# A change to a kernel

A Trainium2 kernel in raw Bass. Each change is traced through the code before it is run; then its result is given, and at the end why.

## The inputs

From the reference program:

~~~python
D_MODEL = 1024
BATCH = 1
SEQ = 256
DEPTH = 1
D_MIX = 2 * D_MODEL
ATTN_WIDTH = D_MIX // 2
SB_HEAD_DIM = 64
SB_HEADS = ATTN_WIDTH // SB_HEAD_DIM
SB_BLOCK = 128
SSD_WIDTH = D_MIX - ATTN_WIDTH
SSD_HEAD_DIM = 64
SSD_HEADS = SSD_WIDTH // SSD_HEAD_DIM
SSD_GROUPS = 2
SSD_STATE = 128
SSD_CONV_K = 4
SSD_CHUNK = 128
SSD_CONV_CH = SSD_WIDTH + 2 * SSD_GROUPS * SSD_STATE
IN_SPLITS = (ATTN_WIDTH, ATTN_WIDTH, ATTN_WIDTH, SSD_WIDTH, SSD_WIDTH,
             SSD_GROUPS * SSD_STATE, SSD_GROUPS * SSD_STATE, SSD_HEADS)
D_IN = sum(IN_SPLITS)
MEM_LEN = 256
XA_HEADS = 4
XA_HEAD_DIM = D_MODEL // XA_HEADS
D_FF = 2816
EPS = 1e-6
D_CONV = 512
CONV_GROUPS = 8
CONV_WIDTH = 3
HG_HEADS = 4
HG_KD = 128
HG_VD = 128
D_HG = HG_HEADS * HG_KD
D_MIX_2 = D_CONV + D_HG
D_IN_2 = 3 * D_CONV + 4 * D_HG
CHUNK = 32
PEER_HEADS = 8
N_KEYS = 128
N_EXPERTS = N_KEYS * N_KEYS
D_QUERY = 256
HALF_Q = D_QUERY // 2
PEER_TOPK = 16
TOKEN_BLOCK = 128
_drawn_inputs = setup_inputs
def setup_inputs(seed=0):
    out = dict(first_inputs(seed))
    for name, value in second_inputs(seed + 1).items():
        if name != "x":
            out[name + "_2"] = value
    return out
def setup_inputs(seed=0):
    import zlib
    import numpy as np
    out = dict(_drawn_inputs(seed))
    spreads = {}
    factors = {'ffn1_post_g': 3.427,
     'conv_b': 2.771,
     'ssd_norm_g': 3.692,
     'attn_norm_g': 3.743,
     'mix_post_g': 2.876,
     'xa_pre_g': 3.299,
     'xa_post_g': 3.294,
     'ffn2_pre_g': 11.729,
     'ffn2_post_g': 20.773,
     'norm_mix_2': 3.147,
     'conv_gain_2': 45.72,
     'hg_lb_logits_2': 8.0,
     'hg_gain_2': 22.562,
     'norm_ffn_2': 31.027,
     'norm_f_2': 7.709}
    for name, (base, spread) in spreads.items():
        noise = np.random.default_rng([zlib.crc32(name.encode()), seed]).standard_normal(out[name].shape)
        drawn = base * np.exp(spread * noise) if base else spread * noise
        out[name] = __import__('jax').numpy.asarray(drawn.astype(out[name].dtype))
    for name, factor in factors.items():
        out[name] = (out[name] * factor).astype(out[name].dtype)
    return out
~~~

## The kernel

This version passes the check below. Parts that the changes do not touch are left out, as marked.

~~~python
from contextlib import ExitStack
import numpy as np
import concourse.bass as bass
from concourse import mybir
F32 = mybir.dt.float32
F32R = mybir.dt.float32r
U32 = mybir.dt.uint32
ACT = mybir.ActivationFunctionType
ALU = mybir.AluOpType
AX_X = mybir.AxisListType.X
P = 128
SEQ = 256
TT = SEQ // P
D = 1024
# ... lines 15 to 19 left out
BLK = 1024
SLOTS = 4
PB = 4
KB = 1024
# ... lines 24 to 30 stand in the diff
    BASE[_name] = N_BLOCKS
    N_BLOCKS += _n
EVAC, N_EVAC = {}, 0
for _name, _n in (("kv0", 1), ("w_in", 11), ("kv1", 1), ("kv2", 1), ("kv3", 1), ("xa_q", 2), ("w_in_2", 7), ("peer_q", 4)):
    EVAC[_name] = N_EVAC
    N_EVAC += _n
POST_AT = [BASE["kv0"], BASE["kv3"], BASE["ffn2_up"], BASE["w_in_2"], N_BLOCKS]
GAIN_COL = {"mem": 0, "ffn1": 8, "mix": 16, "xa": 24, "ffn2": 32, "mix2": 40, "peer": 48,
# ... lines 39 to 50 stand in the diff
    def __init__(self, engine, semaphore):
        self.engine, self.semaphore, self.count = engine, semaphore, 0
        self.dyn, self.scale = None, 1
    def __call__(self, instruction):
        self.count += 1
        instruction.then_inc(self.semaphore, 1)
        self.engine.wait_ge(self.semaphore, at(self.count, self.dyn, self.scale))
    def enter(self, dyn, each):
        self.dyn, self.scale, self.began = dyn, each, self.count
    def leave(self, times):
        assert self.count - self.began == self.scale
# ... lines 62 to 68 stand in the diff
        return nc.alloc_sbuf_tensor_at(name, shape, dt, offset=B0 + int(kb * KB))
    def sem(name):
        return ctx.enter_context(nc.semaphore(name))
    PS = ctx.enter_context(nc.psum_tensor("ps", [P, 4096], F32))
    PAIR = [PS[:, 0:1024], PS[:, 1024:2048]]
    ACC = PS[:, 2048:4096].rearrange("p (t n) -> p t n", t=TT)
# ... lines 75 to 83 left out
    TMP = sb("tmp", [P, TT, D], 81)
    ROWG = sb("row_gain", [P, D], 89)
    COLS = sb("cols", [P, N_COLS], 93)
    STAT = sb("stat", [P, 64], 93.75)
# ... lines 88 to 99 left out
    BEFORE = sb("before", [P, P], 95.5)
# ... lines 101 to 132 left out
    ST2 = sb("hg_states", [P, 7, 4, P], 189)
    GROUP64 = sb("group64", [P, P], 203)
    IN_CHUNK = sb("in_chunk", [P, P], 203.5)
# ... lines 136 to 162 stand in the diff
    SS = sb("ssd_small", [P, 16, 32], 202.5)
    FUTURE = sb("future", [P, P], 204.5)
    CV = sb("conv_out", [P, 12, SEQ], 157)
    XSN = sb("xs_tokens", [P, TT, D], 169)
    AU = sb("adt_upto", [P, 16, P], 113)
    LM = sb("decay", [P, 16, P], 121)
    XD = sb("xs_dt", [P, TT, D], 193)
# ... lines 170 to 181 left out
    loaded = [sem(f"loaded{i}") for i in range(SLOTS)]
    w_high, w_split, w_used = sem("w_high_done"), sem("w_split_done"), sem("w_used")
    const_in, x_in, mem_in, row_in = sem("const_in"), sem("x_in"), sem("mem_in"), sem("row_in")
    out_done = sem("out_done")
# ... lines 186 to 214 left out
    kv_ps, s_ok = sem("kv_psum"), sem("states_ok")
    keys_in, iota_ok, injected = sem("keys_in"), sem("iota_ok"), sem("residual_in_psum")
    ks_ps, ks_sb, hot_one, hot_ok, hot_used = (
# ... lines 218 to 228 stand in the diff
    @block.sync
    def _(sp):
        sp.dma_start(H[:], x.rearrange("(t p) d -> p t d", p=P)).then_inc(x_in, 16)
        sp.dma_start(COLS[:], cols).then_inc(const_in, 16)
        sp.dma_start(RING[:, 0, :], stream[0]).then_inc(loaded[0], 16)
        sp.dma_start(MEM[:], mem.rearrange("(t p) d -> p t d", p=P)).then_inc(mem_in, 16)
        for n in range(1, SLOTS):
            sp.dma_start(RING[:, n, :], stream[n]).then_inc(loaded[n], 16)
        sp.dma_start(WDT[:], w_dt).then_inc(small_in, 16)
        sp.dma_start(SMALL[:], small_row[0].partition_broadcast(P)).then_inc(small_in, 16)
        def load(n, dyn=None):
# ... lines 240 to 279 stand in the diff
        pool.memset(IDENT[:], 0.0).then_inc(ident_zero, 1)
        pool.wait_ge(ident_zero, 1)
        pool.affine_select(out=IDENT[:], in_=IDENT[:], compare_op=ALU.not_equal, fill=1.0, base=0,
                           pattern=[[-1, P]], channel_multiplier=1).then_inc(ident_ok, 1)
        pool.dma_start(ROWG[:], rows[0].partition_broadcast(P)).then_inc(row_in, 16)
# ... lines 285 to 293 left out
        def row_gain(k):
            pool.wait_ge(h_done, 2 * k)
            pool.dma_start(ROWG[:], rows[k].partition_broadcast(P)).then_inc(row_in, 16)
# ... lines 297 to 299 left out
        def ssd():
            pool.wait_ge(dt_d, 3)
            for tt in range(TT):
# ... lines 303 to 306 left out
                pool.tensor_tensor(AU[:], SS[:, 12, tt * 16:tt * 16 + 16].unsqueeze(2).to_broadcast([P, 16, P]),
                                   UPTO[:].unsqueeze(1).to_broadcast([P, 16, P]), ALU.mult).then_inc(au_ok, 1)
# ... lines 309 to 335 left out
        pool.dma_start(KEYS[:], keys).then_inc(keys_in, 16)
        pool.iota(IOTA[:], pattern=[[1, P]], base=0, channel_multiplier=0,
                  allow_small_or_imprecise_dtypes=True).then_inc(iota_ok, 1)
        pool.wait_ge(iota_ok, 1)
        for tt in range(TT):
            for p in range(2):
                pool.wait_ge(hot_one, 2 * tt + p + 1)
# ... lines 343 to 375 stand in the diff
        def split(n0, count, dyn=None):
            for n in range(n0, n0 + count):
                act.wait_ge(loaded[n % SLOTS], at(16 * (n // SLOTS + 1), dyn, 16 // SLOTS))
                if dyn is not None or n >= SLOTS:
                    act.wait_ge(w_used, at(n - SLOTS + 1, dyn))
                act.activation(WH[:, n % SLOTS, :], RING[:, n % SLOTS, :], ACT.Copy).then_inc(w_high, 1)
        def split_run(n0, count):
# ... lines 383 to 389 left out
        def prenorm(k, src, gain, high=XTH, k0=0, groups=1, updates=None, between=None):
            w = D // groups
            def squares(tt):
                if updates is not None:
                    act.wait_ge(h_done, updates + tt + 1)
                for g in range(groups):
                    n = tt * groups + g
                    act.activation(XN[:, tt, g * w:g * w + w], src[:, tt, g * w:g * w + w], ACT.Square,
                                   accum_out=STAT[:, n:n + 1]).then_inc(sq_done, 1)
# ... lines 399 to 415 left out
        def evac(stage, dst, n, parity, dyn=None):
            act.wait_ge(w_used, at(BASE[stage] + PB * (n + 1), dyn, PB))
            act.activation(dst(n, dyn)[:, 0:512], PAIR[parity][:, 0:512], ACT.Copy).then_inc(evac_a, 1)
        def ffn_up(stage, f):
            b, e = BASE[stage], f * FFN_PANELS
            def silu(p, parity, dyn=None):
                act.wait_ge(w_used, at(b + PB * (p + 1), dyn, PB))
                if dyn is not None or e + p >= 2:
                    act.wait_ge(hidden_done, at(e + p - 1, dyn))
# ... lines 425 to 427 left out
            def high(p, parity, dyn=None):
                act.wait_ge(ht_ps, at(e + p + 1, dyn))
                act.activation(HTH[:, bass.ds(at(2 * p, dyn, 2), 2), :] if dyn is not None
                               else HTH[:, 2 * p:2 * p + 2, :],
                               ACC[:, 0, 512 * parity:512 * parity + 512].rearrange("p (k t) -> p k t", k=2),
                               ACT.Copy).then_inc(ht_high, 1)
# ... lines 434 to 448 left out
        def post_square(k, scratch=XN):
            for tt in range(TT):
                if tt:
                    act.wait_ge(w_used, POST_AT[k])
                else:
                    act.wait_ge(acc0_done, k + 1 + (k > 3))
                act.activation(scratch[:, tt, :], ACC[:, tt, :], ACT.Square,
                               accum_out=STAT[:, 16 + tt:17 + tt]).then_inc(psq_done, 1)
                act.wait_ge(pinv_done, 2 * k + tt + 1)
                act.activation(STAT[:, 20 + tt:21 + tt], STAT[:, 18 + tt:19 + tt], ACT.Sqrt).then_inc(prs_done, 1)
        def plain(stage, panels, dst, after=()):
# ... lines 460 to 483 left out
        act.activation(WDTH[:], WDT[:], ACT.Copy).then_inc(wdt_high, 1)
# ... lines 485 to 539 left out
        for tt in range(TT):
            act.wait_ge(xs_ps, tt + 1)
            act.activation(XSN[:, tt, 0:512], PS[:, 0:512], ACT.Copy).then_inc(xs_sb, 1)
# ... lines 543 to 549 left out
            if tt == 0:
                act.wait_ge(st_ps, 1)
                act.activation(ST[:], PS[:, 1024:2048], ACT.Copy).then_inc(st_ok, 1)
# ... lines 553 to 561 left out
        for tt in range(TT):
# ... lines 563 to 569 left out
        act.activation(PT[:, 0:4, :], XT_PS[:, 0:4, :], ACT.Copy).then_inc(xp_sb, 1)
        for bank in range(4):
            act.wait_ge(xo_ps, bank + 1)
            act.activation(HTH[:, 2 * bank:2 * bank + 2, :],
                           PS[:, 2048 + bank * 512:2560 + bank * 512].rearrange("p (k t) -> p k t", k=2),
                           ACT.Copy).then_inc(xo_high, 1)
# ... lines 576 to 613 left out
        act.activation(KE[:].rearrange("p t h n -> p (t h n)"), PS[:, 0:1024], ACT.Copy).then_inc(hg_a, 1)
# ... lines 615 to 617 left out
        act.activation(ST2[:, 0, :, :].rearrange("p h n -> p (h n)"), PS[:, 2048:2560], ACT.Copy).then_inc(s_ok, 1)
# ... lines 619 to 621 left out
        act.activation(XTH[:, 0:4, :], Y[:], ACT.Copy).then_inc(c2_a, 1)
# ... lines 623 to 627 left out
        act.activation(STAT[:, 48:56], STAT[:, 40:48], ACT.Sqrt).then_inc(hg_a, 1)
        act.wait_ge(hg_p, 5)
        act.activation(XTH[:, 4:8, :], XT_PS[:, 4:8, :], ACT.Copy, scale=COLS[:, HG_GAIN:HG_GAIN + 1]).then_inc(hg_a, 1)
        act.preload_act_table_set("sqrt_and_others")
        split_run(BASE["w_out_2"] + PB, 8)
        prenorm(8, H, "peer", updates=8)
        plain("peer_q", 4, mixer_dst)
        for tt in range(TT):
# ... lines 636 to 707 stand in the diff
        chain = Chain(dve, dve_chain)
        def split(n0, count, dyn=None):
            for n in range(n0, n0 + count):
                dve.wait_ge(w_high, at(n + 1, dyn))
                dve.tensor_tensor(WL[:, n % SLOTS, :], RING[:, n % SLOTS, :],
                                  WH[:, n % SLOTS, :].bitcast(F32), ALU.subtract).then_inc(w_split, 1)
        def split_run(n0, count):
# ... lines 715 to 721 left out
        def inverse(src, dst, width=D):
            chain(dve.tensor_scalar(dst, src, 1.0 / width, EPS, ALU.mult, ALU.add))
            return dve.reciprocal(dst, dst)
        def first_inverse(k, groups=1):
            dve.wait_ge(sq_done, SQUARES[k] + groups)
            inverse(STAT[:, 0:groups], STAT[:, 4:4 + groups], D // groups).then_inc(inv_done, 1)
        def prenorm(k, src, gain, high=XTH, low=XTL, k0=0, groups=1, between=None, begun=False):
# ... lines 729 to 732 left out
            inverse(STAT[:, groups:n], STAT[:, 4 + groups:4 + n], w).then_inc(inv_done, 1)
# ... lines 734 to 740 left out
            for kt in range(KT):
                dve.wait_ge(xt_high, k * KT + (kt | 1) + 1)
                dve.scalar_tensor_tensor(low[:, k0 + kt, :], XT_PS[:, kt, :],
                                         COLS[:, GAIN_COL[gain] + kt:GAIN_COL[gain] + kt + 1],
                                         high[:, k0 + kt, :].bitcast(F32), ALU.mult, ALU.subtract).then_inc(xt_low, 1)
        def evac(stage, dst, n, parity, dyn=None):
            dve.wait_ge(w_used, at(BASE[stage] + PB * (n + 1), dyn, PB))
            dve.tensor_copy(dst(n, dyn)[:, 512:1024], PAIR[parity][:, 512:1024]).then_inc(evac_d, 1)
        def ffn_up(stage, f):
            b, e = BASE[stage], f * FFN_PANELS
            def hidden(p, parity, dyn=None):
                dve.wait_ge(silu_done, at(e + p + 1, dyn))
                if dyn is not None or e + p >= 2:
                    dve.wait_ge(ht_ps, at(e + p - 1, dyn))
# ... lines 755 to 757 left out
            def low(p, parity, dyn=None):
                dve.wait_ge(ht_high, at(e + p + 1, dyn))
                w = bass.ds(at(2 * p, dyn, 2), 2) if dyn is not None else slice(2 * p, 2 * p + 2)
                dve.tensor_tensor(HTL[:, w, :],
                                  ACC[:, 0, 512 * parity:512 * parity + 512].rearrange("p (k t) -> p k t", k=2),
                                  HTH[:, w, :].bitcast(F32), ALU.subtract).then_inc(ht_low, 1)
# ... lines 764 to 778 left out
        def post_add(k, factor, norm, block):
            dve.wait_ge(row_in, 16 * (k + 1))
            for tt in range(TT):
                dve.wait_ge(psq_done, 2 * k + tt + 1)
                inverse(STAT[:, 16 + tt:17 + tt], STAT[:, 18 + tt:19 + tt]).then_inc(pinv_done, 1)
                dve.wait_ge(prs_done, 2 * k + tt + 1)
                dve.scalar_tensor_tensor(TMP[:, tt, :], ACC[:, tt, :], STAT[:, 20 + tt:21 + tt],
                                         ROWG[:], ALU.mult, ALU.mult).then_inc(dve_chain, 1)
# ... lines 787 to 794 left out
        def plain(stage, panels, dst, after=()):
# ... lines 796 to 818 left out
        dve.tensor_tensor(WDTL[:], WDT[:], WDTH[:].bitcast(F32), ALU.subtract).then_inc(wdt_ok, 1)
# ... lines 820 to 906 left out
        for tt in range(TT):
            dve.wait_ge(xs_ps, tt + 1)
            dve.tensor_copy(XSN[:, tt, 512:1024], PS[:, 512:1024]).then_inc(xs_sb, 1)
        for tt in range(TT):
# ... lines 911 to 934 left out
        for tt in range(TT):
# ... lines 936 to 939 left out
        for tt in range(TT):
# ... lines 941 to 943 left out
            dve.tensor_tensor(PE_[:, tt, :, :], PE_[:, tt, :, :],
                              STAT[:, 48:56][:, s].unsqueeze(2).to_broadcast([P, 4, SEQ]), ALU.mult).then_inc(xs_norm, 1)
        dve.wait_ge(xp_ps, 2)
        dve.tensor_copy(PT[:, 4:8, :], XT_PS[:, 4:8, :]).then_inc(xp_sb, 1)
        for bank in range(4):
            dve.wait_ge(xo_high, bank + 1)
            k2 = slice(2 * bank, 2 * bank + 2)
            dve.tensor_tensor(HTL[:, k2, :], PS[:, 2048 + bank * 512:2560 + bank * 512].rearrange("p (k t) -> p k t", k=2),
                              HTH[:, k2, :].bitcast(F32), ALU.subtract).then_inc(xo_low, 1)
# ... lines 953 to 961 left out
        dve.tensor_tensor(LBS[:, 0:2, :], lb, LBS[:, 4, :].unsqueeze(1).to_broadcast([P, 2, 4]),
                          ALU.subtract).then_inc(hg_d, 1)
# ... lines 964 to 978 left out
        def after_g():
# ... lines 980 to 984 left out
            dve.tensor_tensor(chunks(KEN), chunks(GC)[:, :, HG_CHUNK - 1:].to_broadcast([P, 32, HG_CHUNK]), chunks(GC),
                              ALU.subtract).then_inc(hg_d, 1)
# ... lines 987 to 1005 left out
        for tt in range(TT):
# ... lines 1007 to 1029 left out
        dve.tensor_tensor(XTL[:, 0:4, :], Y[:], XTH[:, 0:4, :].bitcast(F32), ALU.subtract).then_inc(c2_d, 1)
        dve.wait_ge(hg_a, 9)
        chain(dve.tensor_scalar(STAT[:, 40:48], STAT[:, 32:40], 1.0 / P, EPS, ALU.mult, ALU.add))
        dve.reciprocal(STAT[:, 40:48], STAT[:, 40:48]).then_inc(hg_d, 1)
        dve.wait_ge(hg_a, 10)
        for tt in range(TT):
# ... lines 1036 to 1041 left out
        dve.scalar_tensor_tensor(XTL[:, 4:8, :], XT_PS[:, 4:8, :], COLS[:, HG_GAIN:HG_GAIN + 1],
                                 XTH[:, 4:8, :].bitcast(F32), ALU.mult, ALU.subtract).then_inc(hg_d, 1)
        split_run(BASE["w_out_2"] + PB, 8 - 1)
        for tt in range(TT):
            if tt:
                dve.wait_ge(w_used, BASE["peer_q"])
            else:
                dve.wait_ge(acc0_done, 5)
            dve.tensor_tensor(H[:, tt, :], H[:, tt, :], ACC[:, tt, :], ALU.add).then_inc(h_done, 1)
# ... lines 1051 to 1061 stand in the diff
            def each(instruction):
                for r in range(rows):
                    last = instruction(r)
                    if r < rows - 1:
# ... lines 1066 to 1073 left out
        def keys_of(tt):
            dve.wait_ge(hot_ok, 2 * tt + 2)
            for p in range(2):
                dve.reduce_sum(ROUTE[:, tt, p, :], HOT[:, p, :, :], AX_X).then_inc(hot_used, 1)
                tick(long=True)
        dve.wait_ge(iota_ok, 1)
# ... lines 1080 to 1086 stand in the diff
            tick(long=True)
            if tt:
                keys_of(0)
            best16(CAND[:, tt, :, :], 8, CTOP[:, tt, :, :], CAT[:, tt, :, :])
            at_ = CAT[:, tt, :, :].rearrange("p h k -> p (h k)")
            dve.tensor_scalar(CDIG[:, tt, 0, :], at_, 4, None, ALU.logical_shift_right)
# ... lines 1093 to 1096 left out
            for p in range(2):
                dve.tensor_tensor(HOT[:, p, :, :], CDIGF[:, tt, p, :].unsqueeze(2).to_broadcast([P, 128, 16]),
                                  IOTA[:, 0:16].unsqueeze(1).to_broadcast([P, 128, 16]),
                                  ALU.is_equal).then_inc(hot_one, 1)
                tick(long=True)
# ... lines 1102 to 1156 stand in the diff
            pe.matmul(out, high, w_hi, start=start, stop=False, skip_group_check=True)
            pe.matmul(out, low, w_hi, start=False, stop=False, skip_group_check=True)
            return pe.matmul(out, high, w_lo, start=False, stop=stop, skip_group_check=True)
# ... lines 1160 to 1167 left out
        def panel_tokens(n0, pair, dyn=None, blocks=range(PB), high=XTH, low=XTL):
            for b in blocks:
                s = (n0 + b) % SLOTS
                pe.wait_ge(w_split, at(n0 + b + 1, dyn))
# ... lines 1172 to 1177 left out
                last.then_inc(w_used, 1)
        def panel_features(n0, pair, dyn=None, blocks=range(PB), high=XTH, low=XTL):
            for b in blocks:
                s = (n0 + b) % SLOTS
                pe.wait_ge(w_split, at(n0 + b + 1, dyn))
# ... lines 1183 to 1187 left out
                last.then_inc(w_used, 1)
# ... lines 1189 to 1194 left out
        def ffn_up(stage, f):
            b, e = BASE[stage], f * FFN_PANELS
            def up(p, parity, dyn=None):
                if dyn is not None or e + p >= 2:
                    pe.wait_ge(hidden_done, at(e + p - 1, dyn))
                panel_tokens(b + PB * p, PAIR[parity], None if dyn is None else dyn * PB)
            def turn(p, parity, dyn=None):
                pe.wait_ge(hidden_done, at(e + p + 1, dyn))
                if dyn is not None or e + p >= 2:
                    pe.wait_ge(ht_low, at(e + p - 1, dyn))
# ... lines 1205 to 1221 left out
        def rows_product(stage, kts, high=HTH, low=HTL):
            for kt in range(kts):
                n = BASE[stage] + kt
                pe.wait_ge(w_split, n + 1)
# ... lines 1226 to 1233 left out
                last.then_inc(w_used, 1)
# ... lines 1235 to 1301 left out
        for tt in range(TT):
# ... lines 1303 to 1340 left out
        for tt in range(TT):
# ... lines 1342 to 1353 left out
        for tt in range(TT):
# ... lines 1355 to 1380 left out
        for tt in range(TT):
# ... lines 1382 to 1412 left out
        for tt in range(TT):
# ... lines 1414 to 1416 left out
        for tt in range(TT):
# ... lines 1418 to 1421 left out
        def chunk_kv(tt):
            for j in range(4 - tt):
                rows = slice(HG_CHUNK * j, HG_CHUNK * (j + 1))
# ... lines 1425 to 1439 left out
        for tt in range(TT):
# ... lines 1441 to 1448 left out
            for n in range(max(1, 4 * tt), 4 * tt + 4):
                rows = slice(HG_CHUNK * (n % 4), HG_CHUNK * (n % 4 + 1))
# ... lines 1451 to 1458 left out
        for tt in range(TT):
# ... lines 1460 to 1465 left out
        rows_product("w_out_2", 8, XTH, XTL)
        transpose_norm(8)
        plain("peer_q", "ffff")
# ... lines 1469 to 1487 stand in the diff
            for hp in range(16):
# ... lines 1489 to 1506 stand in the diff
            if tt:
                pe.wait_ge(rt_ok, tt)
# ... lines 1509 to 1562 stand in the diff
    return w.reshape(PB, 2, P, n, 512).transpose(3, 0, 2, 1, 4).reshape(n * PB, P, BLK)
def row_blocks(w):
    return w.reshape(-1, P, BLK)
def gate_up(w):
    return w.reshape(D, 2, FFN_PANELS, 256).transpose(0, 2, 1, 3).reshape(D, 2 * D_FF)
def col(v):
    return v.reshape(-1, P).T
def kernel(**inputs):
    import concourse.bacc as bacc
    from concourse.bass_utils import run_bass_kernel_spmd
    a = {k: np.ascontiguousarray(v) for k, v in inputs.items()}
# ... lines 1574 to 1580 stand in the diff
        panels(np.concatenate([g["w_in"][:, :3072], g["w_in"][:, 4096:5632], g["w_in"][:, 3072:4096]], axis=1)), kv[PB:3 * PB],
        row_blocks(g["w_out"]), kv[3 * PB:], panels(g["xa_wq"]), row_blocks(g["xa_wo"]),
# ... lines 1583 to 1589 stand in the diff
                             "norm_ffn_2", "attn_norm_g", "ssd_norm_g", "conv_gain_2", "hg_gain_2", "conv_b")]
        + [g["conv_w"].reshape(4, 12, P).transpose(2, 1, 0).reshape(P, 48),
           g["conv_w_2"].reshape(3, 4, P).transpose(2, 1, 0).reshape(P, 12),
           g["hg_lb_logits_2"].reshape(2, 4, P).transpose(2, 0, 1).reshape(P, 8)], axis=1)
    arrays = {
        "stream": np.concatenate(parts, axis=0),
        "w_dt": g["w_in"][:, 5632:].reshape(KT, P, 16).transpose(1, 0, 2).reshape(P, KT * 16),
        "cols": cols,
        "small_row": np.concatenate([g["dt_bias"], g["a_log"], g["d_skip"]]).reshape(1, 48),
        "rows": np.stack([g["ffn1_post_g"], g["mix_post_g"], g["xa_post_g"], g["ffn2_post_g"], g["norm_f_2"]]),
        "x": a["x"].reshape(SEQ, D),
        "mem": a["mem"].reshape(SEQ, D),
        "keys": g["peer_keys_2"].reshape(16, P, P).transpose(2, 0, 1),
    }
# ... lines 1604 to 1610 stand in the diff
~~~

## The check

Each version is built for the chip and then run in the instruction-level simulator with its race detector on. The run must end, and the outputs must be finite and agree with the reference within bounds. A version can fail by a data race, a semaphore race, a deadlock, NaN or inf, wrong values, a read of memory that it has not written, or a refusal by the build. The simulator fills memory that was never written with NaN and refuses most reads of bytes that still belong to an earlier tile.

## Change 1, to the kernel above

~~~diff
--- before.py
+++ after.py
@@ -24,7 +24,7 @@
 STREAM = [
     ("ffn1_up", 44), ("ffn1_down", 22), ("kv0", 4), ("w_in", 44), ("kv1", 4), ("kv2", 4), ("w_out", 16),
     ("kv3", 4), ("xa_q", 8), ("xa_o", 8), ("ffn2_up", 44), ("ffn2_down", 22), ("w_in_2", 28),
-    ("w_out_2", 8), ("peer_q", 16), ("peer", 256),
+    ("w_out_2", 8), ("peer_q", 16), ("peer_u", 128), ("peer_v", 128),
 ]
 BASE, N_BLOCKS = {}, 0
 for _name, _n in STREAM:
@@ -39,12 +39,12 @@
             "attn": 56, "ssd": 64}
 CONV_GAIN2, HG_GAIN, CONV_B, CONV_W, CONV_W2, LB = 72, 76, 77, 89, 137, 149
 N_COLS = 157
-EARLY = 64
-SEARCH = 60
-TURN = 12
-TURNS = EARLY // 4
-EARLY_OUT = [SEARCH // 4 + (EARLY - SEARCH) // 2] * 2 + [SEARCH // 4] * 2
-GROUPS = SEQ // 4 // (EARLY - SEARCH)
+EXPERT_BLOCKS = 128
+TURN = 4
+EXPS_AT, ROUTED_AT, ROUTE_T_AT = 72, 80, 96
+SCORES_FREE_AT = 64
+GROUP = 4
+GROUPS = SEQ // GROUP
 HG_CHUNK = 32
 SQUARES = [0, 2, 4, 6, 8, 12, 14, 16, 18, 20]
 class Chain:
@@ -62,7 +62,7 @@
         self.count, self.dyn, self.scale = self.began + times * self.scale, None, 1
 def at(static, dyn=None, scale=1):
     return static if dyn is None else dyn * scale + static
-def build(nc, stream, w_dt, cols, small_row, rows, x, mem, keys, early, out):
+def build(nc, stream, w_dt, cols, small_row, rows, x, mem, keys, out):
     ctx = ExitStack()
     B0 = 16512
     def sb(name, shape, kb, dt=F32):
@@ -136,27 +136,28 @@
     CHUNK_ON = sb("chunk_on", [P, 4 * SEQ], 85)
     LBS = sb("lower_bound", [P, 8, 4], 204)
     QP = R[:, 0:4, :].rearrange("p a (b t) -> p (a b) t", t=SEQ)
-    SC = sb("key_scores", [P, TT, 16, P], 129)
-    KEYS = sb("keys_sb", [P, 16, P], 145)
-    TOP = sb("top", [P, TT, 16, 16], 153)
-    TOP_AT = sb("top_at", [P, TT, 16, 16], 155, U32)
-    TOP_ATF = sb("top_at_f", [P, TT, 16, 16], 157)
-    CAND = sb("candidates", [P, TT, 8, 256], 159)
-    CTOP = sb("cand_top", [P, TT, 8, 16], 175)
-    CAT = sb("cand_at", [P, TT, 8, 16], 176, U32)
-    CDIG = sb("cand_digits", [P, TT, 2, 128], 177, U32)
-    CDIGF = sb("cand_digits_f", [P, TT, 2, 128], 179)
-    HOT = sb("digit_hot", [P, 2, 128, 16], 181)
-    ROUTE = sb("route", [P, TT, 3, 128], 197)
-    GSUM = sb("gate_sum", [P, TT, 16], 200)
-    ROUTE_T = sb("routeT", [P, 3, SEQ], 66.5)
-    OA = sb("gate_at_key1", [P, 8, P], 69.5)
-    OB = sb("one_at_key2", [P, 8, P], 73.5)
+    KEYS = sb("keys_sb", [P, 16, P], 129)
+    SC = sb("key_scores", [P, TT, 16, P], 145)
+    TOP = sb("top", [P, TT, 16, 16], 161)
+    TOP_AT = sb("top_at", [P, TT, 16, 16], 163, U32)
+    TOP_ATF = sb("top_at_f", [P, TT, 16, 16], 165)
+    CAND = sb("candidates", [P, TT, 8, 256], 167)
+    CTOP = sb("cand_top", [P, TT, 8, 16], 183)
+    CAT = sb("cand_at", [P, TT, 8, 16], 184, U32)
+    CDIG = sb("cand_digits", [P, TT, 2, 128], 185, U32)
+    CDIGF = sb("cand_digits_f", [P, TT, 2, 128], 187)
+    HOT = sb("digit_hot", [P, 2, 128, 16], 189)
     IOTA = sb("iota", [P, P], 207)
-    GE = sb("gelu_out", [P, 4, SEQ], 64.5)
-    WTH = sb("expert_w_high", [P, 4, SEQ], 68.5, F32R)
-    WTL = sb("expert_w_low", [P, 4, SEQ], 72.5, F32R)
-    GATES = sb("gates", [P, P, SEQ], 79)
+    OA = sb("gate_at_key1", [P, 2, GROUP, P], 64.5)
+    OB = sb("one_at_key2", [P, 2, GROUP, P], 68.5)
+    ROUTE_T = sb("routeT", [P, 3, SEQ], 72.5)
+    ROUTE = sb("route", [P, TT, 3, 128], 75.5)
+    GSUM = sb("gate_sum", [P, TT, 16], 78.5)
+    GE = sb("expert_w", [P, EXPERT_BLOCKS, SEQ], 79)
+    WTH = sb("expert_w_high", [P, 4, SEQ], 48, F32R)
+    WTL = sb("expert_w_low", [P, 4, SEQ], 52, F32R)
+    LAST_GAIN = sb("last_gain", [P, D], 56)
+    RESULT = sb("result", [P, TT, D], 0)
     WDT = sb("w_dt_sb", [P, KT * 16], 201)
     WDTH = sb("w_dt_high", [P, KT * 16], 201.5, F32R)
     WDTL = sb("w_dt_low", [P, KT * 16], 202, F32R)
@@ -218,11 +219,9 @@
         sem("key_scores_psum"), sem("key_scores_copied"), sem("hot_one"), sem("hot_ok"), sem("hot_used"))
     gd_ok, gexp_ok, route_ok, rt_ps, rt_ok = (sem("gate_diff"), sem("gate_exp"), sem("route_ok"), sem("routeT_psum"),
                                               sem("routeT_ok"))
-    key1_ok, key2_ok, hot4_ok, g_ps, g_sb = sem("ones_at_key1"), sem("ones_at_key2"), sem("gate_at_key1_ok"), sem("gates_psum"), sem("gates_copied")
-    gelu_ok, prod_ok, wt_high, wt_low = (sem("gelu_done"), sem("weighted"), sem("weighted_high"),
-                                         sem("weighted_low"))
-    early_out = [sem(f"early_out{i}") for i in range(4)]
-    early_in = [sem(f"early_in{i}") for i in range(4)]
+    key1_ok, key2_ok, g_ps = sem("gate_at_key1_ok"), sem("one_at_key2_ok"), sem("gates_psum")
+    tops_ok, gelu_ok, prod_ok, wt_high, wt_low = (sem("tops_ok"), sem("gelu_done"), sem("weighted"),
+                                                  sem("weighted_high"), sem("weighted_low"))
     final_ok = sem("final_ok")
     yz_ok, z_silu, y_done = sem("yz_ok"), sem("z_silu"), sem("y_done")
     block = ctx.enter_context(nc.Block())
@@ -240,40 +239,12 @@
             sp.wait_ge(w_split, at(n - SLOTS + 1, dyn))
             src = stream[n] if dyn is None else stream[bass.ds(dyn + n, 1)].rearrange("a p c -> (a p) c")
             sp.dma_start(RING[:, n % SLOTS, :], src).then_inc(loaded[n % SLOTS], 16)
-        b = BASE["peer"]
-        with sp.Fori(0, (b + 8) // SLOTS - 1) as i:
+        with sp.Fori(0, N_BLOCKS // SLOTS - 1) as i:
             for n in range(SLOTS, 2 * SLOTS):
                 load(n, i * SLOTS)
-        with sp.Fori(0, SEARCH // SLOTS) as i:
-            for n in range(SLOTS):
-                load(b + 8 + n, i * SLOTS)
-                sp.wait_ge(gelu_ok, i * SLOTS + (n + 1))
-                sp.dma_start(early[bass.ds(i * SLOTS + n, 1)].rearrange("a p t -> (a p) t"), GE[:, n, :]
-                             ).then_inc(early_out[n], 16)
-        for n in range(SEARCH, EARLY):
-            load(b + 8 + n)
-            sp.wait_ge(gelu_ok, n + 1)
-            sp.dma_start(early[n], GE[:, n % 2, :]).then_inc(early_out[n % 2], 16)
-        def load_early(turn, k, dyn=None):
-            n = 4 * turn + k
-            src = early[n] if dyn is None else early[bass.ds(dyn * 4 + n, 1)].rearrange("a p t -> (a p) t")
-            sp.dma_start(GE[:, k, :], src).then_inc(early_in[k], 16)
-        for n in range(4):
-            sp.wait_ge(early_out[n], 16 * EARLY_OUT[n])
-        sp.wait_ge(g_sb, 64)
-        for k in range(4):
-            load_early(0, k)
-        with sp.Fori(0, TURNS - 1) as i:
-            for j in range(TURN):
-                load(b + EARLY + 8 + j, i * TURN)
-                if 5 <= j < 9:
-                    sp.wait_ge(wt_low, i * 8 + j)
-                    load_early(1, j - 5, i)
-        for n in range(N_BLOCKS - 4, N_BLOCKS):
-            load(n)
         for tt in range(TT):
             sp.wait_ge(final_ok, tt + 1)
-            sp.dma_start(out[tt * P:(tt + 1) * P, :], TMP[:, tt, :]).then_inc(out_done, 16)
+            sp.dma_start(out[tt * P:(tt + 1) * P, :], RESULT[:, tt, :]).then_inc(out_done, 16)
         sp.wait_ge(out_done, 32)
     @block.gpsimd
     def _(pool):
@@ -343,33 +314,8 @@
                 hot = HOT[:, p, :, :].rearrange("p (h k) j -> p h k j", h=8)
                 pool.tensor_tensor(hot, hot, TOP_ATF[:, tt, p:16:2, :].unsqueeze(2).to_broadcast([P, 8, 16, 16]),
                                    ALU.mult).then_inc(hot_ok, 1)
-        with pool.Fori(0, SEQ // 8) as i:
-            for q in range(2):
-                pool.wait_ge(key1_ok, i * 2 + (q + 1))
-                hot = OA[:, 4 * q:4 * q + 4, :]
-                gate = ROUTE_T[:, 2, bass.ds(i * 8 + 4 * q, 4)].unsqueeze(2).to_broadcast([P, 4, P])
-                pool.tensor_tensor(hot, hot, gate, ALU.mult).then_inc(hot4_ok, 1)
-        def product(v, k, tile, dyn=None):
-            g = GATES[:, tile, :] if dyn is None else GATES[:, bass.ds(dyn * 4 + tile, 1), :]
-            if dyn is not None:
-                g = g.rearrange("p a t -> p (a t)")
-            pool.tensor_tensor(GE[:, k, :], GE[:, k, :], g, ALU.mult).then_inc(prod_ok, 1)
-        pool.wait_ge(g_sb, 64)
-        for k in range(4):
-            pool.wait_ge(early_in[k], 16)
-            product(k, k, k)
-        with pool.Fori(0, TURNS - 1) as i:
-            for k in range(4):
-                pool.wait_ge(gelu_ok, i * 4 + (EARLY + k + 1))
-                product(4 + k, k, EARLY + k, i)
-            for k in range(4):
-                pool.wait_ge(early_in[k], i * 16 + 32)
-                product(8 + k, k, 4 + k, i)
-        for k in range(4):
-            pool.wait_ge(gelu_ok, 2 * EARLY - 4 + k + 1)
-            product(2 * EARLY - 4 + k, k, 2 * EARLY - 4 + k)
-        pool.wait_ge(prod_ok, 2 * EARLY)
-        pool.dma_start(ROWG[:], rows[4].partition_broadcast(P)).then_inc(row_in, 16)
+        pool.wait_ge(g_ps, GROUPS)
+        pool.dma_start(LAST_GAIN[:], rows[4].partition_broadcast(P)).then_inc(row_in, 16)
     @block.scalar
     def _(act):
         chain = Chain(act, act_chain)
@@ -636,72 +582,42 @@
             act.wait_ge(ks_ps, tt + 1)
             act.activation(SC[:, tt, :, :].rearrange("p a n -> p (a n)"), PS[:, 2048:4096], ACT.Copy).then_inc(ks_sb, 1)
         act.wait_ge(injected, 1)
-        b = BASE["peer"]
-        def early_tile(n, buf, written, dyn=None):
-            act.wait_ge(w_used, at(b + n + 1, dyn, 4))
-            if dyn is not None or written:
-                act.wait_ge(early_out[buf], at(16 * written, dyn, 16))
-            act.activation(GE[:, buf, :], PS[:, n % 2 * 512:n % 2 * 512 + SEQ], ACT.Gelu).then_inc(gelu_ok, 1)
-            split(b + n + 4, 1, None if dyn is None else dyn * 4)
-        for n in range(4):
-            early_tile(n, n, 0)
-        with act.Fori(1, SEARCH // 4) as i:
-            for n in range(4):
-                early_tile(n, n, 0, i)
+        b, m = BASE["peer_u"], BASE["peer_v"]
+        def u_tile(n, dyn=None):
+            act.wait_ge(w_used, at(b + n + 1, dyn))
+            slot = GE[:, n, :] if dyn is None else GE[:, bass.ds(dyn + n, 1), :].rearrange("p a t -> p (a t)")
+            act.activation(slot, PS[:, n % 2 * 512:n % 2 * 512 + SEQ], ACT.Gelu).then_inc(gelu_ok, 1)
+            split(b + n + 4, 1, dyn)
+        def u_tiles(n0, n1):
+            with act.Fori(0, (n1 - n0) // 4) as i:
+                for n in range(4):
+                    u_tile(n0 + n, i * 4)
+        u_tiles(0, SCORES_FREE_AT)
+        act.wait_ge(tops_ok, 2)
+        u_tiles(SCORES_FREE_AT, EXPS_AT)
         for tt in range(TT):
             act.wait_ge(gd_ok, tt + 1)
             act.activation(CTOP[:, tt, :, :], CTOP[:, tt, :, :], ACT.Exp).then_inc(gexp_ok, 1)
-        def route_copy(tt):
+        u_tiles(EXPS_AT, ROUTED_AT)
+        act.wait_ge(route_ok, 2)
+        u_tiles(ROUTED_AT, ROUTE_T_AT)
+        for tt in range(TT):
             act.wait_ge(rt_ps, tt + 1)
             act.activation(ROUTE_T[:, :, tt * P:(tt + 1) * P], PS[:, 1024:1408].rearrange("p (a n) -> p a n", a=3),
                            ACT.Copy).then_inc(rt_ok, 1)
-        def gates_copy(group, dyn=None):
-            act.wait_ge(g_ps, at(group + 1, dyn))
-            t = bass.ds(at(4 * group, dyn, 4), 4)
-            o = 1024 + 512 * (group % 2)
-            act.activation(GATES[:, :, t], PS[:, o:o + 512].rearrange("p (t n) -> p n t", t=4),
-                           ACT.Copy).then_inc(g_sb, 1)
-        act.wait_ge(early_out[2], 16 * EARLY_OUT[2])
-        act.wait_ge(early_out[3], 16 * EARLY_OUT[3])
-        route_copy(0)
-        route_copy(1)
-        for n in range(EARLY - SEARCH):
-            early_tile(SEARCH + n, n % 2, SEARCH // 4 + n // 2)
-            with act.Fori(0, GROUPS // 2) as i:
-                for g in range(2):
-                    gates_copy(GROUPS * n + g, i * 2)
-        def high(v, dyn=None, last_use=None):
-            act.wait_ge(prod_ok, at(v + 1, dyn, 8))
-            if last_use is not None:
-                act.wait_ge(w_used, at(last_use + 1, dyn, TURN))
-            act.activation(WTH[:, v % 4, :], GE[:, v % 4, :], ACT.Copy).then_inc(wt_high, 1)
-        def u_tile(k, dyn=None):
-            act.wait_ge(w_used, at(b + EARLY + k + 1, dyn, TURN))
-            act.wait_ge(wt_low, at(k + 1, dyn, 8))
-            act.activation(GE[:, k, :], PS[:, k * 512:k * 512 + SEQ], ACT.Gelu).then_inc(gelu_ok, 1)
-        m = b + EARLY
-        for k in range(4):
-            high(k)
-        with act.Fori(0, TURNS - 1) as i:
-            for k in range(4):
-                u_tile(k, i)
-                split(m + k + 4, 1, i * TURN)
-            for k in range(4):
-                high(4 + k, i, m + 4 + k)
-                split(m + k + 8, 1, i * TURN)
-            for k in range(4):
-                high(8 + k, i, m + 8 + k)
-                split(m + k + 12, 1, i * TURN)
-        m, v = m + (TURNS - 1) * TURN, (TURNS - 1) * 8
-        for k in range(4):
-            act.wait_ge(w_used, m + k + 1)
-            act.wait_ge(wt_low, v + k + 1)
-            act.activation(GE[:, k, :], PS[:, k * 512:k * 512 + SEQ], ACT.Gelu).then_inc(gelu_ok, 1)
-            split(m + k + 4, 1)
+        u_tiles(ROUTE_T_AT, EXPERT_BLOCKS)
+        def high(v, dyn=None):
+            slot = GE[:, v, :] if dyn is None else GE[:, bass.ds(dyn + v, 1), :].rearrange("p a t -> p (a t)")
+            act.activation(WTH[:, v % 4, :], slot, ACT.Copy).then_inc(wt_high, 1)
+        act.wait_ge(prod_ok, GROUPS // 2)
+        for v in range(4):
+            high(v)
+        with act.Fori(0, (EXPERT_BLOCKS - 4) // 4) as i:
+            for v in range(4):
+                act.wait_ge(w_used, i * 4 + (m + v + 1))
+                high(v + 4, i * 4)
+                split(m + v + 4, 1, i * 4)
         act.preload_act_table_set("sqrt_and_others")
-        for k in range(4):
-            high(v + 4 + k, None, m + 4 + k)
-            split(m + k + 8, 1)
         post_square(4, MEM)
     @block.vector
     def _(dve):
@@ -1051,11 +967,11 @@
         split(BASE["w_out_2"] + PB + 8 - 1, 1)
         prenorm(8, H, "peer")
         plain("peer_q", 4, mixer_dst)
-        b = BASE["peer"]
+        b, m = BASE["peer_u"], BASE["peer_v"]
         ticks = [0, 0]
         def tick(long=False):
             ticks[0] += not long
-            if (long or ticks[0] % 5 == 0) and ticks[1] < SEARCH:
+            if (long or ticks[0] % 5 == 0) and ticks[1] < EXPS_AT:
                 split(b + PB + ticks[1], 1)
                 ticks[1] += 1
         def best16(values, rows, top, places):
@@ -1080,7 +996,7 @@
         for tt in range(TT):
             dve.wait_ge(ks_sb, tt + 1)
             best16(SC[:, tt, :, :], 16, TOP[:, tt, :, :], TOP_AT[:, tt, :, :])
-            dve.tensor_copy(TOP_ATF[:, tt, :, :], TOP_AT[:, tt, :, :])
+            dve.tensor_copy(TOP_ATF[:, tt, :, :], TOP_AT[:, tt, :, :]).then_inc(tops_ok, 1)
             chain(dve.tensor_tensor(CAND[:, tt, :, :].rearrange("p h (a b) -> p h a b", a=16),
                                     TOP[:, tt, 0:16:2, :].unsqueeze(3).to_broadcast([P, 8, 16, 16]),
                                     TOP[:, tt, 1:16:2, :].unsqueeze(2).to_broadcast([P, 8, 16, 16]), ALU.add))
@@ -1102,55 +1018,64 @@
             chain(dve.tensor_copy(GSUM[:, tt, 8:16].unsqueeze(2), CTOP[:, tt, :, 0:1]))
             dve.tensor_tensor(CTOP[:, tt, :, :], CTOP[:, tt, :, :],
                               GSUM[:, tt, 8:16].unsqueeze(2).to_broadcast([P, 8, 16]), ALU.subtract).then_inc(gd_ok, 1)
-        split(b + PB + ticks[1], SEARCH - 2 - ticks[1])
-        ticks[1] = SEARCH - 2
         keys_of(1)
+        split(b + PB + ticks[1], EXPS_AT - ticks[1])
         for tt in range(TT):
             dve.wait_ge(gexp_ok, tt + 1)
             chain(dve.reduce_sum(GSUM[:, tt, 0:8], CTOP[:, tt, :, :], AX_X))
             chain(dve.reciprocal(GSUM[:, tt, 0:8], GSUM[:, tt, 0:8]))
             dve.tensor_tensor(ROUTE[:, tt, 2, :].rearrange("p (h k) -> p h k", h=8), CTOP[:, tt, :, :],
                               GSUM[:, tt, 0:8].unsqueeze(2).to_broadcast([P, 8, 16]), ALU.mult).then_inc(route_ok, 1)
-        def gate_hot(group, dyn=None, late=True):
+        with dve.Fori(0, (EXPERT_BLOCKS - EXPS_AT) // 4) as i:
+            split(b + PB + EXPS_AT, 4, i * 4)
+        def key1_gate(group, dyn=None, late=True):
             if late:
-                dve.wait_ge(g_ps, at(group - 1, dyn))
-            t, q = bass.ds(at(4 * group, dyn, 4), 4), 4 * (group % 2)
-            for p, hot, done in ((0, OA, key1_ok), (1, OB, key2_ok)):
-                dve.tensor_tensor(hot[:, q:q + 4, :], IOTA[:].unsqueeze(1).to_broadcast([P, 4, P]),
-                                  ROUTE_T[:, p, t].unsqueeze(2).to_broadcast([P, 4, P]), ALU.is_equal).then_inc(done, 1)
+                dve.wait_ge(g_ps, at(group - 1, dyn, 4))
+            for j in range(GROUP):
+                k1, gate = (ROUTE_T[:, a, bass.ds(at(GROUP * group + j, dyn, 4 * GROUP), 1)] for a in (0, 2))
+                last = dve.tensor_scalar(OA[:, group % 2, j, :], IOTA[:], k1, gate, ALU.is_equal, ALU.mult)
+            last.then_inc(key1_ok, 1)
+            t = bass.ds(at(GROUP * group, dyn, 4 * GROUP), GROUP)
+            dve.tensor_tensor(OB[:, group % 2, :, :], IOTA[:].unsqueeze(1).to_broadcast([P, GROUP, P]),
+                              ROUTE_T[:, 1, t].unsqueeze(2).to_broadcast([P, GROUP, P]),
+                              ALU.is_equal).then_inc(key2_ok, 1)
+        def weigh(pair, dyn=None):
+            dve.wait_ge(g_ps, at(2 * pair + 2, dyn, 4))
+            w = GE[:, :, bass.ds(at(2 * GROUP * pair, dyn, 4 * GROUP), 2 * GROUP)]
+            o = pair % 2 * 1024
+            dve.tensor_tensor(w, PS[:, o:o + 1024].rearrange("p (t n) -> p n t", n=P), w, ALU.mult).then_inc(prod_ok, 1)
         dve.wait_ge(rt_ok, 2)
-        for g in range(GROUPS):
-            gate_hot(g, late=g >= 2)
-        split(b + SEARCH + 4, 1)
-        for n in range(1, EARLY - SEARCH):
-            with dve.Fori(0, GROUPS // 2) as i:
-                for g in range(2):
-                    gate_hot(GROUPS * n + g, i * 2)
-            split(b + SEARCH + 4 + n, 1)
+        key1_gate(0, late=False)
+        key1_gate(1, late=False)
+        dve.wait_ge(gelu_ok, EXPERT_BLOCKS)
+        key1_gate(2)
+        key1_gate(3)
+        weigh(0)
+        with dve.Fori(1, GROUPS // 4) as i:
+            key1_gate(0, i)
+            key1_gate(1, i)
+            weigh(-1, i)
+            key1_gate(2, i)
+            key1_gate(3, i)
+            weigh(0, i)
+        weigh(GROUPS // 2 - 1)
         def low(v, dyn=None):
-            dve.wait_ge(wt_high, at(v + 1, dyn, 8))
-            dve.tensor_tensor(WTL[:, v % 4, :], GE[:, v % 4, :], WTH[:, v % 4, :].bitcast(F32),
-                              ALU.subtract).then_inc(wt_low, 1)
-        m = b + EARLY
-        for k in range(4):
-            low(k)
-        with dve.Fori(0, TURNS - 1) as i:
-            for j in range(TURN):
-                if j >= 4:
-                    low(j, i)
-                split(m + 4 + j, 1, i * TURN)
-        m, v = m + (TURNS - 1) * TURN, (TURNS - 1) * 8
-        for j in range(8):
-            if j >= 4:
-                low(v + j)
-            split(m + 4 + j, 1)
+            dve.wait_ge(wt_high, at(v + 1, dyn))
+            slot = GE[:, v, :] if dyn is None else GE[:, bass.ds(dyn + v, 1), :].rearrange("p a t -> p (a t)")
+            dve.tensor_tensor(WTL[:, v % 4, :], slot, WTH[:, v % 4, :].bitcast(F32), ALU.subtract).then_inc(wt_low, 1)
+        for v in range(4):
+            low(v)
+        with dve.Fori(0, (EXPERT_BLOCKS - 4) // 4) as i:
+            for v in range(4):
+                low(v + 4, i * 4)
+                split(m + v + 4, 1, i * 4)
         dve.wait_ge(row_in, 16 * 5)
         for tt in range(TT):
             dve.wait_ge(psq_done, 9 + tt)
             inverse(STAT[:, 16 + tt:17 + tt], STAT[:, 18 + tt:19 + tt]).then_inc(pinv_done, 1)
             dve.wait_ge(prs_done, 9 + tt)
-            dve.scalar_tensor_tensor(TMP[:, tt, :], ACC[:, tt, :], STAT[:, 20 + tt:21 + tt],
-                                     ROWG[:], ALU.mult, ALU.mult).then_inc(final_ok, 1)
+            dve.scalar_tensor_tensor(RESULT[:, tt, :], ACC[:, tt, :], STAT[:, 20 + tt:21 + tt],
+                                     LAST_GAIN[:], ALU.mult, ALU.mult).then_inc(final_ok, 1)
     @block.tensor
     def _(pe):
         def product(out, high, low, w_hi, w_lo, start, stop):
@@ -1469,19 +1394,17 @@
         pe.wait_ge(keys_in, 16)
         pe.wait_ge(evac_a, EVAC["peer_q"] + 4)
         pe.wait_ge(evac_d, EVAC["peer_q"] + 4)
-        b = BASE["peer"]
-        def u_block(n, bank, dyn=None):
-            s = n % SLOTS
-            pe.wait_ge(w_split, at(n + 1, dyn))
+        b, m = BASE["peer_u"], BASE["peer_v"]
+        def u_block(n, dyn=None):
+            s, bank = n % SLOTS, n % 2
+            if dyn is not None or n >= 2:
+                pe.wait_ge(gelu_ok, at(n - 1, dyn))
+            pe.wait_ge(w_split, at(b + n + 1, dyn))
             o = PS[:, bank * 512:bank * 512 + SEQ]
             for kt in range(KT):
                 w = slice(kt * P, (kt + 1) * P)
                 last = product(o, WH[:, s, w], WL[:, s, w], XTH[:, kt, :], XTL[:, kt, :], kt == 0, kt == KT - 1)
             last.then_inc(w_used, 1)
-        def early_tile(n, dyn=None, late=True):
-            if late:
-                pe.wait_ge(gelu_ok, at(n - 1, dyn))
-            u_block(b + n, n % 2, dyn)
         for tt in range(TT):
             if tt:
                 pe.wait_ge(ks_sb, tt)
@@ -1489,18 +1412,18 @@
                 last = pe.matmul(PS[:, 2048 + hp * P:2048 + (hp + 1) * P], QP[:, hp, tt * P:(tt + 1) * P], KEYS[:, hp, :],
                                  start=True, stop=True)
             last.then_inc(ks_ps, 1)
-            early_tile(tt, late=False)
+            u_block(tt)
         pe.wait_ge(ks_sb, 2)
         for tt in range(TT):
             for half in range(2):
                 w = slice(half * 512, half * 512 + 512)
                 last = pe.matmul(ACC[:, tt, w], IDENT[:], H[:, tt, w], start=True, stop=False, skip_group_check=True)
         last.then_inc(injected, 1)
-        early_tile(2)
-        early_tile(3)
-        with pe.Fori(1, SEARCH // 4) as i:
+        u_block(2)
+        u_block(3)
+        with pe.Fori(1, ROUTE_T_AT // 4) as i:
             for n in range(4):
-                early_tile(n, i * 4)
+                u_block(n, i * 4)
         for tt in range(TT):
             pe.wait_ge(route_ok, tt + 1)
             pe.wait_ge(hot_used, 2 * tt + 2)
@@ -1509,54 +1432,43 @@
             for a in range(3):
                 last = pe.transpose(PS[:, 1024 + a * P:1152 + a * P], ROUTE[:, tt, a, :], IDENT[:])
             last.then_inc(rt_ps, 1)
+        with pe.Fori(ROUTE_T_AT // 4, EXPERT_BLOCKS // 4) as i:
+            for n in range(4):
+                u_block(n, i * 4)
         def gates(group, dyn=None, late=True):
-            pe.wait_ge(hot4_ok, at(group + 1, dyn))
-            pe.wait_ge(key2_ok, at(group + 1, dyn))
+            pe.wait_ge(key1_ok, at(group + 1, dyn, 4))
+            pe.wait_ge(key2_ok, at(group + 1, dyn, 4))
             if late:
-                pe.wait_ge(g_sb, at(group - 1, dyn))
-            q = group % 2
-            for j in range(4):
-                o = 1024 + 512 * q + j * P
-                last = pe.matmul(PS[:, o:o + P], OB[:, 4 * q + j, :], OA[:, 4 * q + j, :], start=True, stop=True)
+                pe.wait_ge(prod_ok, at(group // 2 - 1, dyn, 2))
+            for j in range(GROUP):
+                o = 512 * (group % 4) + j * P
+                last = pe.matmul(PS[:, o:o + P], OB[:, group % 2, j, :], OA[:, group % 2, j, :], start=True, stop=True)
             last.then_inc(g_ps, 1)
-        for n in range(EARLY - SEARCH):
-            early_tile(SEARCH + n)
-            if n == 0:
-                pe.wait_ge(rt_ok, 2)
-                gates(0, late=False)
-                gates(1, late=False)
-            first = 1 if n == 0 else 0
-            with pe.Fori(first, GROUPS // 2) as i:
-                for g in range(2):
-                    gates(GROUPS * n + g, i * 2)
-        def v_block(n, v, dyn=None):
-            s = n % SLOTS
-            pe.wait_ge(w_split, at(n + 1, dyn, TURN))
-            pe.wait_ge(wt_low, at(v + 1, dyn, 8))
+        pe.wait_ge(gelu_ok, EXPERT_BLOCKS)
+        for g in range(4):
+            gates(g, late=False)
+        with pe.Fori(1, GROUPS // 4) as i:
+            for g in range(4):
+                gates(g, i)
+        def v_block(v, dyn=None):
+            s = v % SLOTS
+            pe.wait_ge(w_split, at(m + v + 1, dyn))
+            pe.wait_ge(wt_low, at(v + 1, dyn))
             for tt in range(TT):
                 t = slice(tt * P, (tt + 1) * P)
+                end = dyn is None and v == EXPERT_BLOCKS - 1
                 for half in range(2):
                     w = slice(half * 512, half * 512 + 512)
                     last = product(ACC[:, tt, w], WTH[:, v % 4, t], WTL[:, v % 4, t], WH[:, s, w], WL[:, s, w],
-                                   False, dyn is None and v == 2 * EARLY - 1)
-                if dyn is None and v == 2 * EARLY - 1 and tt == 0:
+                                   False, end)
+                if end and tt == 0:
                     last.then_inc(acc0_done, 1)
             last.then_inc(w_used, 1)
-        m = b + EARLY
-        pe.wait_ge(g_sb, 64)
-        pe.wait_ge(gelu_ok, EARLY)
-        with pe.Fori(0, TURNS - 1) as i:
-            for k in range(4):
-                pe.wait_ge(gelu_ok, i * 4 + (EARLY - 3 + k))
-                u_block(m + k, k, i * TURN)
-            for j in range(8):
-                v_block(m + 4 + j, j, i)
-        m, v = m + (TURNS - 1) * TURN, (TURNS - 1) * 8
-        for k in range(4):
-            pe.wait_ge(gelu_ok, 2 * EARLY - 7 + k)
-            u_block(m + k, k)
-        for j in range(8):
-            v_block(m + 4 + j, v + j)
+        with pe.Fori(0, EXPERT_BLOCKS // 4 - 1) as i:
+            for v in range(4):
+                v_block(v, i * 4)
+        for v in range(EXPERT_BLOCKS - 4, EXPERT_BLOCKS):
+            v_block(v)
     ctx.close()
 def panels(w):
     n = w.shape[1] // 512
@@ -1574,7 +1486,6 @@
     g = {k: (v[0] if v.shape[0] == 1 and k not in ("hg_lb_logits_2", "norm_f_2") else v) for k, v in a.items()}
     u = g["peer_u_2"].reshape(P, P, KT, P).transpose(0, 3, 2, 1).reshape(P, P, BLK)
     v = g["peer_v_2"].reshape(P, P, BLK)
-    turns = [part.reshape(TURNS, 4, P, BLK) for part in (u[EARLY:], v[:EARLY], v[EARLY:])]
     kv = panels(g["xa_wkv"])
     parts = [
         panels(gate_up(g["ffn1_w_gu"])), row_blocks(g["ffn1_w_down"]), kv[:PB],
@@ -1583,7 +1494,7 @@
         panels(gate_up(g["ffn2_w_gu"])), row_blocks(g["ffn2_w_down"]),
         panels(g["w_in_2"].reshape(D, 7, 512)[:, [4, 3, 6, 5, 0, 1, 2]].reshape(D, 3584)),
         row_blocks(g["w_out_2"]), panels(g["peer_wq_2"]),
-        u[:EARLY], np.stack(turns, axis=1).reshape(-1, P, BLK),
+        u, v,
     ]
     cols = np.concatenate(
         [col(g[k]) for k in ("mem_g", "ffn1_pre_g", "mix_pre_g", "xa_pre_g", "ffn2_pre_g", "norm_mix_2",
@@ -1604,7 +1515,6 @@
     nc = bacc.Bacc("TRN2", target_bir_lowering=False, num_devices=1)
     ins = [nc.dram_tensor(f"in_{k}", v.shape, F32, kind="ExternalInput").ap() for k, v in arrays.items()]
     out = nc.dram_tensor("out", (SEQ, D), F32, kind="ExternalOutput").ap()
-    early = nc.dram_tensor("early_gelu", (EARLY, P, SEQ), F32, kind="Internal").ap()
-    build(nc, *ins, early, out)
+    build(nc, *ins, out)
     r = run_bass_kernel_spmd(nc, [{f"in_{k}": np.ascontiguousarray(v) for k, v in arrays.items()}], core_ids=[0])
     return r.results[0]["out"].reshape(1, SEQ, D)
~~~

### Trace

1. Hunks in order.
 - STREAM: "peer" 256 becomes peer_u 128 and peer_v 128. Constants are replaced.
 - Buffers: KEYS at 129, SC 145, TOP..HOT 161 to 205. OA, OB, ROUTE_T, ROUTE and GSUM sit at 64.5 to 78.6, GE [P,128,256] at 79, WTH/WTL at 48/52, LAST_GAIN at 56, RESULT at 0.
 - Semaphores: hot4_ok, g_sb, early_in and early_out go; tops_ok arrives.
 - sync: one load loop, no spill, RESULT stored.
 - gpsimd: gate products go; LAST_GAIN is loaded after `g_ps`.
 - scalar: u_tiles in five stretches, then high.
 - vector: split limit EXPS_AT, tops_ok, key1_gate, weigh, low.
 - tensor: u_block, gates in banks 0-3, v_block.
 - host: `u, v` in order, no early tensor.

2. Stream counts. The stages before peer_u total 276, so b=276, m=404, N_BLOCKS=532. `sp.Fori(0, N_BLOCKS // SLOTS - 1)` makes 132 trips, blocks 4..7 first and 528..531 last. All bases are multiples of 4, so `n % SLOTS` in u_block without b still names the right slot.

3. GE addresses. GE takes 128 KiB, 79 to 207, and IOTA starts at 207, so there is no overlap there. Slot n lies at 79+n. KEYS is slots 50-57, SC 66-81, TOP to TOP_ATF 82-87, CAND 88-103, CTOP 104, CAT 105, digits 106-109, HOT 110-125.

4. Does a Gelu tile overwrite live search data? Tiles 0-63 follow the `ks_ps` waits, so KEYS has been read. Tiles 64-71 reach SC, after `act.wait_ge(tops_ok, 2)`, which follows both best16 passes over SC. Tiles 72-79 are still within SC. Tiles 80-95 reach TOP, TOP_ATF and CAND after `route_ok` 2. DVE reached that after keys_of(1), which waited `hot_ok` 4, so Pool's reads of TOP_ATF are finished too. Tiles 96-127 cover CTOP and HOT, both last read before route_ok. No live byte is hit.

5. Can the search and the tiles block each other? Act stops after tile 63, having made w_high up to b+68, that is DVE split indices 0..63. If more than 64 ticks preceded the second tops_ok, DVE would wait for index 64 and neither would move. best16 with 16 rows gives about five passes of 15 or 16 short ticks, so about 16 splits, and about 8 for 8 rows. The pass bodies are left out; this is an estimate. First token tile: 16+1+8+2; second up to tops_ok: 16, about 43 in all. The old cap of 60 also covered nearly the whole search. There is room.

6. Later handoffs. `gd_ok` 2 follows ticks capped at 72, and act passes tiles 64-71 before waiting on gd_ok; PE's tile 71 needs w_split b+72, index 67. `split(b + PB + ticks[1], EXPS_AT - ticks[1])` ends at index 71, made by tile 71. Act then does the Exps; tile 76 needs index 72, which DVE does only after route_ok. DVE gets there because gexp_ok is already 2. The loop of 14 trips covers indices 72..127, ending at block m+3. PE's transposes come after u_block(95), when act has only tile 95 left before waiting `rt_ps`. No cycle.

7. u_block uses banks 0 and 1. Block 2 waits gelu_ok 1, block 127 waits 126, so the bank has been drained each time. The route transposes use bank 2; the second waits `rt_ok` 1.

8. Gate groups. Group 4 (i=1, g=0) writes bank 0 and waits `prod_ok` at(-1,1,2)=1: pair 0 has read banks 0 and 1. Group 6 writes bank 2 and waits 2. Group 63 writes bank 3 and waits 30+1-1=30... recomputed: 63//2-1=30, so pairs 0..29 are done; pair 29 was the last user of banks 2-3. Good. OA and OB alternate by group, and `g_ps` at(group-1) means group-2 has been read.

9. weigh. weigh(-1, i=1) is pair 1: g_ps ≥ 4, column -8+16=8, o=1024. weigh(0,1) is pair 2: g_ps ≥ 6, column 16, o=0. weigh(31) waits 64 and takes columns 248-255. DVE waits for group 5 only after issuing key1_gate(7), and PE's group 5 needs only prod_ok 1, so this proceeds. prod_ok ends at 32, which high waits for. PE writes one pair of banks while DVE reads the other, so the collision named in the Trainium skill's PSUM page does not arise.

10. Operand legality. weigh has one PSUM input and one SBUF input; that page allows only one tensor input from PSUM. Shapes are [P,128,8] both sides. In-place output matches its input element for element. key1_gate's two pointer scalars are both fp32, the same dtype as the VectorE page demands; on the register offsets on them the Trainium skill does not say more.

11. Are products right? The matmul puts key2 on partitions and gate-weighted key1 on columns; u block n holds experts n*128+p, matching GE[p,n,t]. `stream` lists v in the same order.

12. V phase. high(v+4) waits w_used m+v+1, so WTH slot v%4 has been consumed; low follows wt_high v+5. v_block(127) waits w_split m+128 and wt_low 128. The last loop trip, i=30, splits m+127. acc0_done reaches 6 as post_square(4) expects.

13. Moved low buffers. The declarations of RING, XTH, H and IDENT are left out. WTH at 48 is written after prod_ok 32, LAST_GAIN after g_ps 64, RESULT after psq_done: in each case all u blocks (for RESULT all stream reads) are over. IDENT is read at the transposes after GE slots 0-95 are written; the printed layout begins at 64.5 both before and after, leaving a [P,P] gap at 64, but its place is not shown. KEYS's move to 129 likewise depends on an unseen wait before its DMA.

14. row_in: the fifth load brings 80, awaited by DVE; earlier loads were consumed already, so no increments mix.

15. Weighing. No fault followed from printed lines. The riskiest new access is Gelu writing over SC, closed by `act.wait_ge(tops_ok, 2)`, with the tick count leaving room. The remaining doubt is the unseen addresses. A pass is the forecast.

Verdict before the run: it passes the check (chance of passing: 77 in 100).

### Result

The version passed the check. It also gave the right result on a Trainium2 chip.

## Why change 1 passed

A near version was refused by the build:

~~~text
AssertionError: tensor_tensor on nc.gpsimd: is_equal with in0 dt.float32, in1 dt.float32 and out dt.float32 has no Pool-engine datapath: with a floating-point out the Pool engine runs only pow, or add, subtract and mult on floating-point inputs (neuron-cc: NCC_IBIR766 "the Pool engine only supports pow/add/subtract/mult for float TensorTensor", or NCC_IXCG966 / NCC_IXCG083 when in0 is a 32- or 64-bit integer); use nc.vector.tensor_tensor
  line 1526, in kernel: build(nc, *ins, out)
  line 249, in build: @block.gpsimd
  line 325, in _: key2_hot(0, late=False)
  line 321, in key2_hot: pool.tensor_tensor(OB[:, group % 2, :, :], IOTA[:].unsqueeze(1).to_broadcast([P, GROUP, P]),
~~~

From that version to this one:

~~~diff
--- before.py
+++ after.py
@@ -315,17 +315,5 @@
                 pool.tensor_tensor(hot, hot, TOP_ATF[:, tt, p:16:2, :].unsqueeze(2).to_broadcast([P, 8, 16, 16]),
                                    ALU.mult).then_inc(hot_ok, 1)
-        def key2_hot(group, dyn=None, late=True):
-            if late:
-                pool.wait_ge(g_ps, at(group - 1, dyn))
-            t = bass.ds(at(GROUP * group, dyn, GROUP), GROUP)
-            pool.tensor_tensor(OB[:, group % 2, :, :], IOTA[:].unsqueeze(1).to_broadcast([P, GROUP, P]),
-                               ROUTE_T[:, 1, t].unsqueeze(2).to_broadcast([P, GROUP, P]),
-                               ALU.is_equal).then_inc(key2_ok, 1)
-        pool.wait_ge(rt_ok, 2)
-        key2_hot(0, late=False)
-        key2_hot(1, late=False)
-        with pool.Fori(1, GROUPS // 2) as i:
-            for g in range(2):
-                key2_hot(g, i * 2)
+        pool.wait_ge(g_ps, GROUPS)
         pool.dma_start(LAST_GAIN[:], rows[4].partition_broadcast(P)).then_inc(row_in, 16)
     @block.scalar
@@ -1048,4 +1036,8 @@
                 last = dve.tensor_scalar(OA[:, group % 2, j, :], IOTA[:], k1, gate, ALU.is_equal, ALU.mult)
             last.then_inc(key1_ok, 1)
+            t = bass.ds(at(GROUP * group, dyn, 4 * GROUP), GROUP)
+            dve.tensor_tensor(OB[:, group % 2, :, :], IOTA[:].unsqueeze(1).to_broadcast([P, GROUP, P]),
+                              ROUTE_T[:, 1, t].unsqueeze(2).to_broadcast([P, GROUP, P]),
+                              ALU.is_equal).then_inc(key2_ok, 1)
         def weigh(pair, dyn=None):
             dve.wait_ge(g_ps, at(2 * pair + 2, dyn, 4))
~~~

The message states the rule that decides the near version. With a floating-point out, a Pool tensor_tensor runs only pow, or add, subtract and mult on floating-point inputs.

The near version built OB with `pool.tensor_tensor(OB[:, group % 2, :, :]` and `ALU.is_equal`, and was refused at `key2_hot(0, late=False)`. Here the same compare is `dve.tensor_tensor(OB[:, group % 2, :, :]`, inside `key1_gate`, on the engine the message names. The tensor_tensor left on Pool in the hot loop uses `ALU.mult`.

The move keeps the order. `dve.wait_ge(rt_ok, 2)` guards the read of ROUTE_T, and `dve.wait_ge(g_ps, at(group - 1, dyn, 4))` covers OB as well as OA. PE still waits `key2_ok` beside `key1_ok`. With the Pool loop gone, `pool.wait_ge(g_ps, GROUPS)` holds the LAST_GAIN load until all 64 gate groups are done.

Apart from engine choice, reuse of the search buffers is the delicate place. GE slots 66 to 81 cover SC, and `act.wait_ge(tops_ok, 2)` precedes tile 64. The near version was refused by the build, so it does not test that wait; no run of a version without it is shown.

The trace in hindsight. The forecast was right. Steps 4 and 8 carry it, on buffer reuse and bank handoff. Step 10 checked operands but not which engine runs is_equal, the point the near version failed on.

False: step 2, "All bases are multiples of 4": kv0 begins at 66 and w_in at 70, for example; the slot argument needs only b=276 and m=404, which are. Step 6, "act has only tile 95 left": u_block(95) waits gelu_ok 94, so tiles 94 and 95 may remain; step 13's "after GE slots 0-95 are written" has the same slip. Step 9, "DVE waits for group 5 only after issuing key1_gate(7)": that group's own first line waits g_ps 6, which is group 5; group 5 needs prod_ok 1, so nothing blocks. Step 13, "for RESULT all stream reads", holds for RING only: RESULT's tt=0 waits only acc0_done, so the tt=1 matmuls of block 127 may still run, on WH and WL.

Steps 5 and 13 rested on left-out lines. The pass settles the tick count and addresses for this run.

To carry over. When one-hot compares move between engines, check the instruction, its ALU operation and output dtype against what that engine accepts: here a tensor_tensor is_equal with a float32 out is refused on Pool and runs on the Vector engine. Then check that the waits for the operand and the reused buffer moved with it.
